# A change to a kernel

A Trainium2 kernel in raw Bass. Each change is traced through the code before it is run; then its result is given, and at the end why.

## The inputs

From the reference program:

~~~python
D_MODEL = 1024
BATCH = 1
SEQ = 256
DEPTH = 2
GRID_W = 64
CTX_LEN = 256
HEAD_DIM = 64
ROPE_FREQS = HEAD_DIM // 4
ROPE_THETA = 10000.0
ATTN_SCALE = HEAD_DIM ** -0.5
NEG_INF = -1e30
Q_BLOCK = 128
WINDOW = 128
A_HEADS = 8
A_KV = 2
W_HEADS = 8
W_KV = 2
HY_WIDTH = 512
HY_SHORT = 3
HY_BANDS = 16
HY_EMB = 1 + 2 * HY_BANDS
HY_HIDDEN = 64
HY_TARGET = 1e-2
HY_FAST_DECAY = 0.3
HY_SLOW_DECAY = 1.5
N_BRANCH = 3
N_GROUPS = 4
EXPERTS_PER_GROUP = 4
N_EXPERTS = N_GROUPS * EXPERTS_PER_GROUP
TOP_K = 2
D_EXPERT = 512
N_MOD = 6
EPS = 1e-6
IN_SPLITS = (A_HEADS * HEAD_DIM, A_KV * HEAD_DIM, A_KV * HEAD_DIM, 3 * HY_WIDTH,
             W_HEADS * HEAD_DIM, W_KV * HEAD_DIM, W_KV * HEAD_DIM, N_BRANCH * D_MODEL)
IN_OFFSETS = tuple(int(o) for o in np.cumsum(IN_SPLITS)[:-1])
D_IN = int(sum(IN_SPLITS))
F32 = jnp.float32
kernel_name = 'hybrid_flow_trunk'
~~~

The reference program's inputs, by name, type and shape:

~~~text
x: float32 [1, 256, 1024]
c: float32 [1, 1024]
ctx: float32 [1, 256, 1024]
c_ctx: float32 [1024]
ada_w: float32 [2, 1024, 6144]
ada_b: float32 [2, 6144]
norm1_g: float32 [2, 1024]
norm2_g: float32 [2, 1024]
w_in: float32 [2, 1024, 6144]
qk_g: float32 [2, 4, 64]
hy_short_w: float32 [2, 3, 1536]
hy_short_b: float32 [2, 1536]
hy_f_w1: float32 [2, 33, 64]
hy_f_b1: float32 [2, 64]
hy_f_freq: float32 [2, 64]
hy_f_w2: float32 [2, 64, 64]
hy_f_b2: float32 [2, 64]
hy_f_w3: float32 [2, 64, 1024]
hy_bias: float32 [2, 512]
sinks: float32 [2, 8]
w_branch: float32 [2, 3, 512, 1024]
w_out: float32 [2, 1024, 1024]
router_g_w: float32 [2, 1024, 4]
router_g_b: float32 [2, 4]
router_e_w: float32 [2, 1024, 16]
router_e_b: float32 [2, 16]
exp_w1: float32 [2, 16, 1024, 512]
exp_w3: float32 [2, 16, 1024, 512]
exp_w2: float32 [2, 16, 512, 1024]
~~~

## The kernel

This version passes the check below. Parts that the changes do not touch are left out, as marked.

~~~python
from contextlib import ExitStack
import numpy as np
import concourse.bass as bass
from concourse import mybir
F32 = mybir.dt.float32
F32R = mybir.dt.float32r
BF16 = mybir.dt.bfloat16
ALU = mybir.AluOpType
ACT = mybir.ActivationFunctionType
AX_X = mybir.AxisListType.X
P = 128
D = 1024
KD = D // P
SEQ = 256
LAYERS = 2
HD = 64
HEADS = 8
HW = 512
CH = HW // P
NEXP = 16
NGRP = 4
DE = 512
FE = DE // P
HID = 64
EMB = 33
SLOTS = 3
SLOT = KD * 512
TT = 4
EPS = 1e-6
BIG = 1e30
MAGIC = 12582912.0
TWO_PI = (6.28125, 0.0019350051879882812, 3.0199159819e-07)
PI_MAX = 3.1415925
def chained(engine, own, count):
    def link(ins, sem=None, value=None):
        if sem is None:
            count[0] += 1
            sem, value = own, count[0]
        ins.then_inc(sem, 1)
        engine.wait_ge(sem, value)
    return link
def tiles_of(l):
    return TT if l < LAYERS - 1 else 2
def attention_units(l):
    return [(kind, t, h) for kind in range(2) for t in range(tiles_of(l)) for h in range(HEADS)]
def keys_of(t):
    return (0, 1, 2, 3) if t < 2 else (2, 3)
LAG_PT, LAG_O = 2, 3
# ... lines 49 to 62 left out
R3_COLS = 9216
PARTS_COLS = 2 * D + TT * P
ALLB = tuple(range(8))
CAP = (112, 96)
FILTER_BANKS = tuple(range(6))
MOD_BANKS = (6, 7)
FILTER_SLOTS = (3, 5, 7, 9, 11)
WIDE = 96
SC_BANKS = (7, 5, 6)
OVER_AT = {(what, i): (2 * w + i % 2, i // 2) for w, what in enumerate(("H1", "H3")) for i in range(FE)}
def plan_fills():
    at, count, turn, per = {}, [0] * 8, {}, {}
    def add(key, banks):
        t = turn.get(banks, 0)
        turn[banks] = t + 1
        b = banks[t % len(banks)]
        at[key] = (b, count[b])
        count[b] += 1
    for l in range(LAYERS):
        T = tiles_of(l)
# ... lines 83 to 148 left out
        scatters = [(t, half) for t in range(T) for half in range(2)]
        for half in range(2):
            add((l, "GA0", half), (3 + half,))
        before = list(count)
        add((l, "ST"), (2,))
        add((l, "H1"), (0,))
        add((l, "H3"), (1,))
        for i, (t, half) in enumerate(scatters):
            add((l, "SC", t, half), SC_BANKS[i % 3:i % 3 + 1])
        for half in range(2):
            add((l, "GA", half), (3 + half,))
        for half in range(2):
# ... lines 161 to 164 left out
        for i, (t, half) in enumerate(scatters):
# ... lines 166 to 172 left out
        for what in ("QA", "KV", "QW"):
# ... lines 174 to 180 left out
        for half in range(2):
# ... lines 182 to 186 left out
def build(nc, x, c, ctx_in, c_ctx, ada_w, ada_b, norm1_g, norm2_g, w_in, qk_g, hy_short_w, hy_short_b, hy_f_w1,
# ... lines 188 to 190 left out
    fill_at, fills_per_expert = plan_fills()
# ... lines 192 to 194 left out
    for n, (key, _) in enumerate(loads):
        total[n % SLOTS] += 32 if key[1] == "KV" else 16
        loaded_at.append(total[n % SLOTS])
    with ExitStack() as stack:
        def sb(name, shape):
            return stack.enter_context(nc.sbuf_tensor(name, shape, F32))
        def sem(name):
            return stack.enter_context(nc.semaphore(name))
        ps = [stack.enter_context(nc.psum_tensor(f"bank{b}", [P, 512], F32)) for b in range(8)]
        X = sb("X", [P, TT, D])
        HT = sb("HT", [P, KD, TT * P])
        ring = sb("ring", [P, SLOTS, SLOT])
        R1 = sb("R1", [P, 12 * 512])
        R2 = sb("R2", [P, TT * D])
        with nc.sbuf_tensor("R3", [P, R3_COLS], F32) as R3:
            pass
        parts_r = stack.enter_context(nc.sbuf_tensor("parts_r", [P, PARTS_COLS], F32R))
        sb("R3_rest", [P, R3_COLS - PARTS_COLS])
        KSG = sb("KSG", [P, 5 * HW])
        YA = sb("YA", [P, 2, 512])
        TMP = sb("TMP", [P, 4, 512])
        ident = sb("ident", [P, P])
        ones = sb("ones", [P, P])
        ident_b = stack.enter_context(nc.sbuf_tensor("ident_b", [P, P], BF16))
        DF = sb("DF", [P, 2, 6 * P])
        IF = sb("IF", [P, 4, SEQ])
        ROPE = sb("ROPE", [P, 2, 2, HD])
        CG = sb("CG", [P, 3, 4, HD])
        SG = sb("SG", [P, 2, 4, HD])
        MASK = sb("MASK", [P, 2, SEQ])
        QKG = sb("QKG", [P, LAYERS, 4, HD])
        SINK = sb("SINK", [P, LAYERS, HEADS])
        NSINK = sb("NSINK", [P, LAYERS, HEADS])
        PR = sb("PR", [116, LAYERS, P])
        PC = sb("PC", [P, 116])
        CR = sb("CR", [16, P])
        CC = sb("CC", [P, 16])
        FP = sb("FP", [HID, LAYERS, 3])
        FW = sb("FW", [HID, LAYERS, 2, HID])
        MOD = sb("MOD", [P, 48, 2])
        AM = sb("AM", [P, 2, KD, 2])
        RW = sb("RW", [P, LAYERS, KD, 20])
        RB = sb("RB", [P, LAYERS, 20])
        FIRST = sb("FIRST", [P, 20])
        ST = sb("ST", [P, 64])
        HS = sb("HS", [P, 2, 4, HEADS])
        AT = sb("AT", [P, 2, 5, HEADS])
        NMX = sb("NMX", [P, 4])
        CMB = sb("CMB", [P, TT, NEXP])
        CE = sb("CE", [P, TT])
        TRI = sb("TRI", [P, P])
        IOTA = sb("IOTA", [P, P])
        POS = sb("POS", [P, TT, NEXP + 1])
        CMBX = sb("CMBX", [P, TT, NEXP + 1])
        PCOL = sb("PCOL", [P, TT])
        FLAG = stack.enter_context(nc.sbuf_tensor("FLAG", [P, 1], mybir.dt.int32))
        HALF = sb("HALF", [P, 16])
        KS = KSG[:, :].rearrange("p (m n) -> p m n", m=5)
        GB = KSG[:, 0:2 * D].rearrange("p (s d) -> p s d", s=2)
        UC = R1[:, :].rearrange("p (c n) -> p c n", c=12)
        MT = R1[:, 2048:6144].rearrange("p (k n) -> p k n", k=KD)
        GH = R1[:, 0:2048].rearrange("p (f n) -> p f n", f=FE)
        GM = [R1[:, 2048:2048 + 4 * c] for c in CAP]
        XN = R2[:, :].rearrange("p (t d) -> p t d", t=TT)
        YT = R2[:, :].rearrange("p (a c n) -> p a c n", a=2, c=CH)
        FACC = R2[:, :].rearrange("p (t d) -> p t d", t=TT)
        DEC = R3[:, 0:2048].rearrange("p (t h n) -> p t h n", t=2, h=2)
        W3 = R3[0:HID, 2048:3072]
        FH = R3[:, 3072:5120].rearrange("p (t h n) -> p t h n", t=2, h=2)
        FAB = R3[:, 5120:7168].rearrange("p (t h n) -> p t h n", t=2, h=2)
        FN = R3[:, 7168:7680]
        Z = R3[0:EMB, 7680:7936]
        FT = R3[0:HID, 7936:9216].rearrange("p (a n) -> p a n", a=5)
        QT = R3[:, 0:4096].rearrange("p (a c n) -> p a c n", a=2, c=4)
        KN = YA[:, :, :].rearrange("p a (b n) -> p (a b) n", b=2)
        KT = R3[:, 4096:5120].rearrange("p (a n) -> p a n", a=2)
        V = R3[:, 5120:6144].rearrange("p (t a n) -> p t a n", t=TT, a=2)
        QN = R3[:, 6144:8192].rearrange("p (t n) -> p t n", t=4)
        PB = R3[:, 6144:7680].rearrange("p (t n) -> p t n", t=3)
        PTB = R3[:, 7680:9216].rearrange("p (t n) -> p t n", t=3)
        RT = R3[:, 8448:9216].rearrange("p (a t n) -> p a t n", a=12, t=TT)
        S = R3[:, 2560:2816].bitcast(BF16).rearrange("p (t n) -> p t n", t=TT)
        XG = R3[:, 2816:3840].rearrange("p (k n) -> p k n", k=KD)
        YP = [parts_r[:, p * D:(p + 1) * D] for p in range(2)]
        STB = parts_r[:, 2 * D:2 * D + TT * P]
        TOK = [a.bitcast(BF16).rearrange("p (t d) -> p t d", t=TT)
               for a in (R3[:, 3840:5888], R3[:, 5888:7936], R1[:, 0:2048])]
        TOKR = R1[:, 2048:6144].rearrange("p (t d) -> p t d", t=TT)
        VT = R3[:, 0:2048].rearrange("p (t n) -> p t n", t=TT)
        YS = R3[:, 2048:6144].rearrange("p (s f n) -> p s f n", s=2, f=4)
        bank_full = [sem(f"bank_full{b}") for b in range(8)]
        bank_free = [sem(f"bank_free{b}") for b in range(8)]
# ... lines 287 to 293 left out
        dve_steps = sem("dve_steps")
# ... lines 295 to 321 left out
        places_ready = sem("places_ready")
        tok_high = sem("tok_high")
        tok_mid = sem("tok_mid")
        tok_low = sem("tok_low")
        y_rounded = sem("y_rounded")
        flag_ready = sem("flag_ready")
# ... lines 328 to 332 left out
        def bank(key):
            return ps[fill_at[key][0]]
        def wait_bank(eng, key, more=0):
            b, n = fill_at[key]
            if n:
                eng.wait_ge(bank_free[b], more + n)
        def wait_full(eng, key, more=0):
            b, n = fill_at[key]
            eng.wait_ge(bank_full[b], more + n + 1)
        def wait_read(eng, key, more=0):
            b, n = fill_at[key]
            eng.wait_ge(bank_free[b], more + n + 1)
        def turn(key, e, n):
            return e * fills_per_expert[(key[0], fill_at[key][0])] + n
        def wait_bank_e(eng, key, e):
            b, n = fill_at[key]
            eng.wait_ge(bank_free[b], turn(key, e, n))
        def wait_full_e(eng, key, e, back=0):
            b, n = fill_at[key]
            eng.wait_ge(bank_full[b], turn(key, e, n + 1 - back * fills_per_expert[(key[0], b)]))
        def wait_read_e(eng, key, e, back=0):
            b, n = fill_at[key]
            eng.wait_ge(bank_free[b], turn(key, e, n + 1 - back * fills_per_expert[(key[0], b)]))
        def over_bank(key, T):
            if key[0] == "Y":
                j = 2 * key[1] + key[2]
                return 4 + j % 4, j // 4, T // 2
            return (*OVER_AT[key], 2)
        def full(ins, key):
            ins.then_inc(bank_full[fill_at[key][0]], 1)
        def slot_of(key):
            return load_no[key] % SLOTS
        def wait_slot(eng, key, more=0):
            n = load_no[key]
            eng.wait_ge(slot_loaded[n % SLOTS], more + loaded_at[n])
        def slot(key):
            return ring[:, slot_of(key), :]
        def slot_kn(key):
            return slot(key).rearrange("p (k n) -> p k n", k=KD)
# ... lines 372 to 391 left out
        def row_no(l, norm, t):
            return (0 if l == 0 else TT + T0) + (TT if norm else 0) + t
        def tok_no(l, t, half):
            return (0 if l == 0 else 2 * T0) + 2 * t + half
        def residual_no(l, half, t):
            return (0 if l == 0 else 2 * T0) + 2 * t + half
        block = stack.enter_context(nc.Block())
        @block.sync
        def _(sp):
# ... lines 401 to 417 left out
            def expert_source(l, what, e):
                w = {"W1": exp_w1, "W3": exp_w3, "W2": exp_w2}[what]
                return w[l, e].rearrange("(k p) n -> p k n", p=P)
            def wait_free(l, n, more=None):
                if n < SLOTS:
                    return
                key, last = loads[n - SLOTS]
                wait_full(sp, last)
            for l in range(LAYERS):
                T = tiles_of(l)
# ... lines 428 to 493 left out
        def _(pool):
            link = chained(pool, pool_steps, [0])
            nc.gpsimd.memset(ones[:, :], 1.0).then_inc(ones_ready, 1)
            nc.gpsimd.memset(HALF[:, :], -0.5).then_inc(ones_ready, 1)
            pool.wait_ge(ones_ready, 2)
            def rms_rows(l, norm):
                for t in range(TT if not norm else tiles_of(l)):
                    i = row_no(l, norm, t)
                    pool.wait_ge(squares, i + 1)
                    link(nc.gpsimd.tensor_scalar(ST[:, 8 + t:9 + t], ST[:, t:t + 1], 1.0 / D, EPS, ALU.mult, ALU.add))
                    link(nc.gpsimd.tensor_tensor(ST[:, 16 + t:17 + t], ST[:, 8 + t:9 + t], HALF[:, 0:1], ALU.pow),
                                rstd_ready, i + 1)
            def rms_heads(l, what, t):
                i = proj[(l, what, t)]
                pool.wait_ge(head_sums, i + 1)
                link(nc.gpsimd.tensor_scalar(HS[:, i % 2, 1, :], HS[:, i % 2, 0, :], 1.0 / HD, EPS, ALU.mult, ALU.add))
                link(nc.gpsimd.tensor_tensor(HS[:, i % 2, 2, :], HS[:, i % 2, 1, :], HALF[:, 0:HEADS], ALU.pow),
                            head_rstd, i + 1)
            for l in range(LAYERS):
                rms_rows(l, 0)
                for what in ("QA", "KV", "QW"):
                    for t in range(TT if what == "KV" else tiles_of(l)):
                        rms_heads(l, what, t)
                rms_rows(l, 1)
                for t in range(tiles_of(l)):
                    for half in range(2):
                        cols = slice(512 * half, 512 * half + 512)
                        pool.wait_ge(tok_mid, tok_no(l, t, half) + 1)
                        link(nc.gpsimd.tensor_tensor(TOK[2][:, t, cols], TOKR[:, t, cols], TOK[1][:, t, cols],
                                                     ALU.subtract), tok_low, tok_no(l, t, half) + 1)
        @block.scalar
        def _(act):
            link = chained(act, act_steps, [0])
            def read(ins, key, more=0):
                b, n = fill_at[key]
                link(ins, bank_free[b], more + n + 1)
# ... lines 530 to 575 left out
            def norm_squares(l, norm):
                T = TT if not norm else tiles_of(l)
# ... lines 578 to 588 left out
            def head_square(l, what, t):
                i = proj[(l, what, t)]
                key = (l, what, t)
                wait_full(act, key)
                if what == "KV":
                    b = bank(key)
                    for kind in range(2):
                        link(nc.scalar.copy(V[:, t, kind, :], b[:, 256 * kind + 128:256 * kind + 256]))
                if i >= 2:
                    act.wait_ge(head_sums, i - 1)
                link(nc.scalar.activation(TMP[:, i % 2, :], bank(key)[:, :], ACT.Square), head_squares, i + 1)
            def copy_out(dst, key, src=None):
                wait_full(act, key)
                read(nc.scalar.copy(dst, bank(key)[:, :] if src is None else src), key)
            def copy_gates(l, which):
                for s in range(tiles_of(l) // 2):
                    for half in range(2):
                        copy_out(GB[:, s, 512 * half:512 * half + 512], (l, "GB", which, s, half))
            for l in range(LAYERS):
                T = tiles_of(l)
                N = T * P
# ... lines 610 to 696 left out
                C = CAP[l]
                for half in range(2):
                    key = (l, "GA0", half)
                    copy_out(XG[:, 4 * half:4 * half + 4, 0:C], key,
                             bank(key)[:, 0:4 * C].rearrange("p (k n) -> p k n", k=4))
                with act.Fori(0, NEXP) as e:
                    wait_full_e(act, (l, "H1"), e)
                    wait_read_e(act, (l, "H3"), e, back=1)
                    nc.scalar.activation(TMP[:, 0, 0:4 * C], bank((l, "H1"))[:, 0:4 * C], ACT.Silu) \
                        .then_inc(bank_free[fill_at[(l, "H1")][0]], 1)
                    for half in range(2):
                        key = (l, "GA", half)
                        wait_full_e(act, key, e)
                        nc.scalar.copy(XG[:, 4 * half:4 * half + 4, 0:C],
                                       bank(key)[:, 0:4 * C].rearrange("p (k n) -> p k n", k=4)) \
                            .then_inc(bank_free[fill_at[key][0]], 1)
                    for half in range(2):
                        key = (l, "Y", half)
                        wait_full_e(act, key, e)
                        nc.scalar.copy(YP[0][0:C, 512 * half:512 * half + 512], bank(key)[0:C, :]) \
                            .then_inc(y_rounded, 1)
                act.wait_ge(flag_ready, l + 1)
                over = act.value_load(FLAG[0:1, 0:1], min_val=0, max_val=1)
                with act.If(over > 0):
                    with act.Fori(0, NEXP) as e:
                        for i in range(FE):
# ... lines 723 to 726 left out
                            nc.scalar.activation(TMP[:, i % 2, 0:N], ps[b][:, 0:N], ACT.Silu) \
                                .then_inc(over_free[l][b], 1)
                    act.wait_ge(over_free[l][over_bank(("H3", FE - 1), T)[0]], NEXP * 2 + 1)
        @block.vector
        def _(dve):
            steps = [0]
            link = chained(dve, dve_steps, steps)
            tt, ts, stt = nc.vector.tensor_tensor, nc.vector.tensor_scalar, nc.vector.scalar_tensor_tensor
            def read(ins, key, more=0):
                b, n = fill_at[key]
                link(ins, bank_free[b], more + n + 1)
            def normalise_rows(l, norm):
                for t in range(TT if not norm else tiles_of(l)):
                    i = row_no(l, norm, t)
                    dve.wait_ge(rstd_ready, i + 1)
                    link(ts(XN[:, t, :], X[:, t, :], ST[:, 16 + t:17 + t], None, ALU.mult), rows_ready, i + 1)
            def modulate(l, norm):
                T = TT if not norm else tiles_of(l)
                for k in range(KD):
                    key = (l, "N2" if norm else "N1", k)
                    wait_full(dve, key)
                    for s in range(T // 2):
                        ins = ts(HT[:, k, SEQ * s:SEQ * s + SEQ], bank(key)[:, SEQ * s:SEQ * s + SEQ],
                                 AM[:, norm, k, s:s + 1], MOD[:, (24 if norm else 0) + k, s:s + 1], ALU.mult, ALU.add)
                        if s == T // 2 - 1:
                            read(ins, key)
                        else:
                            link(ins)
            def head_sum(l, what, t):
                i = proj[(l, what, t)]
                dve.wait_ge(head_squares, i + 1)
                sq = TMP[:, i % 2, :]
                if what == "KV":
                    sq = sq.rearrange("p (a n) -> p a n", a=2)[:, :, 0:P].rearrange("p a (h d) -> p a h d", d=HD)
                    dst = HS[:, i % 2, 0, 0:4].rearrange("p (a h) -> p a h", a=2)
                    link(nc.vector.memset(HS[:, i % 2, 0, 4:8], 1.0))
                else:
                    sq = sq.rearrange("p (h d) -> p h d", d=HD)
                    dst = HS[:, i % 2, 0, :]
                link(nc.vector.tensor_reduce(dst, sq, AX_X, ALU.add), head_sums, i + 1)
# ... lines 767 to 794 left out
                    def by_pair(a):
                        return a.rearrange("p (g r) d -> p g r d", g=2)
                    ins = tt(dst, by_pair(mid), cg.unsqueeze(1).to_broadcast([P, 2, 4, HD]), ALU.mult)
                else:
                    def by_pair(a):
                        return a
# ... lines 801 to 818 left out
            for l in range(LAYERS):
                T = tiles_of(l)
                N = T * P
# ... lines 822 to 825 left out
                    read(nc.vector.tensor_copy(CC[:, :], bank((l, "C"))[:, 0:16]), (l, "C"))
# ... lines 827 to 1007 left out
                def red(dst, src):
                    link(nc.vector.tensor_reduce(dst, src, AX_X, ALU.max))
                def op(dst, a, b, alu):
                    link(tt(dst, a, b, alu))
                def first_of_max(dst, src, best, weights, n):
                    op(dst, src, best.to_broadcast([P, T, n]), ALU.is_equal)
                    op(dst, dst, weights, ALU.mult)
                    red(RT[:, 11, 0:T, 0:1], dst)
                    op(dst, dst, RT[:, 11, 0:T, 0:1].to_broadcast([P, T, n]), ALU.is_equal)
# ... lines 1017 to 1051 left out
                C = CAP[l]
# ... lines 1053 to 1066 left out
                link(nc.vector.memset(FACC[:, 0:T, :], 0.0))
# ... lines 1068 to 1077 left out
                base = steps[0]
                with dve.Fori(0, NEXP) as e:
                    nc.vector.tensor_copy(PCOL[:, 0:T], POS[:, 0:T, bass.ds(e + 1, 1)].rearrange("p t a -> p (t a)")) \
                        .then_inc(dve_steps, 1)
                    dve.wait_ge(dve_steps, 2 * e + (base + 1))
                    wait_full_e(dve, (l, "ST"), e)
                    for t in range(T):
                        ins = ts(S[:, t, 0:C], IOTA[:, 0:C], PCOL[:, t:t + 1], None, ALU.is_equal)
                    ins.then_inc(places_ready, 1)
                    key = (l, "H3")
                    wait_full_e(dve, key, e)
                    wait_read_e(dve, (l, "H1"), e)
                    tt(GM[l], TMP[:, 0, 0:4 * C], bank(key)[:, 0:4 * C], ALU.mult) \
                        .then_inc(bank_free[fill_at[key][0]], 1)
# ... lines 1092 to 1094 left out
                    for t in range(T):
                        for half in range(2):
                            key = (l, "SC", t, half)
                            wait_full_e(dve, key, e)
                            cols = slice(512 * half, 512 * half + 512)
                            stt(FACC[:, t, cols], bank(key)[:, :], CE[:, t:t + 1], FACC[:, t, cols],
                                ALU.mult, ALU.add).then_inc(bank_free[fill_at[key][0]], 1)
                    key = (l, "ST")
                    nc.vector.tensor_copy(STB[0:C, 0:N], bank(key)[0:C, 0:N]).then_inc(bank_free[fill_at[key][0]], 1)
                    for half in range(2):
                        key = (l, "Y", half)
                        cols = slice(512 * half, 512 * half + 512)
                        dve.wait_ge(y_rounded, 2 * e + (2 * NEXP * l + half + 1))
                        tt(YP[1][0:C, cols], bank(key)[0:C, :], YP[0][0:C, cols].bitcast(F32), ALU.subtract) \
                            .then_inc(bank_free[fill_at[key][0]], 1)
                steps[0] = base + 2 * NEXP
                wait_read_e(dve, (l, "Y", 1), NEXP - 1)
# ... lines 1112 to 1150 left out
        def _(pe):
            mm = nc.tensor.matmul
            def product(key, dst, pairs):
                for i, (a, b) in enumerate(pairs):
                    ins = mm(dst, a, b, start=(i == 0), stop=(i == len(pairs) - 1))
                return ins
            def norm_transposes(l, norm):
                T = TT if not norm else tiles_of(l)
                for k in range(KD):
                    key = (l, "N2" if norm else "N1", k)
                    wait_bank(pe, key)
                    for t in range(T):
                        if k == 0:
                            pe.wait_ge(rows_ready, row_no(l, norm, t) + 1)
                        ins = nc.tensor.transpose(bank(key)[:, t * P:(t + 1) * P], XN[:, t, k * P:(k + 1) * P],
                                                  ident[:, :])
                    full(ins, key)
            def gate_rows(l, which):
                for s in range(tiles_of(l) // 2):
                    for half in range(2):
                        key = (l, "GB", which, s, half)
                        wait_bank(pe, key)
                        for q in range(4):
                            m = (40 if which else 16) + 4 * half + q
                            ins = mm(bank(key)[:, q * P:(q + 1) * P], MOD[:, m, s:s + 1].to_broadcast([P, P]),
                                     ident[:, :], start=True, stop=True)
                        full(ins, key)
            def token_rows(key, t):
                wait_bank(pe, key)
                w = slot_kn((key[0], key[1], 0))
                full(product(key, bank(key)[:, :], [(HT[:, k, t * P:(t + 1) * P], w[:, k, :]) for k in range(KD)]), key)
            def query_transposes(l, what, src_what, t):
                key = (l, what, t)
                pe.wait_ge(qk_ready, proj[(l, src_what, t)] + 1)
                wait_bank(pe, key)
                for h in range(4):
                    ins = nc.tensor.transpose(bank(key)[:, h * P:(h + 1) * P], QN[:, t, h * P:(h + 1) * P],
                                              ident[:, :])
                full(ins, key)
# ... lines 1190 to 1224 left out
            for l in range(LAYERS):
                T = tiles_of(l)
                N = T * P
# ... lines 1228 to 1393 left out
                C = CAP[l]
# ... lines 1395 to 1409 left out
                full(product(key, bank(key)[:, T * WIDE:(T + 1) * WIDE], [(ones[:, :], sel[:, u]) for u in range(T)]),
                     key)
                def gather(key):
                    for q in range(4):
                        k = 4 * key[2] + q
                        ins = product(key, bank(key)[:, q * C:(q + 1) * C],
                                      [(part[:, t, k * P:(k + 1) * P], S[:, t, 0:C]) for part in TOK
                                       for t in range(T)])
                    full(ins, key)
                def scatter(key):
                    _, _, t, half = key
                    full(product(key, bank(key)[:, :], [(STB[0:C, t * P:(t + 1) * P],
                                                         part[0:C, 512 * half:512 * half + 512]) for part in YP]), key)
                pe.wait_ge(places_ready, (NEXP + 1) * l + 1)
                pe.wait_ge(tok_low, tok_no(l, T - 1, 1) + 1)
                for half in range(2):
                    wait_bank(pe, (l, "GA0", half))
                    gather((l, "GA0", half))
                with pe.Fori(0, NEXP) as e:
                    key = (l, "ST")
# ... lines 1430 to 1433 left out
                    wait_read_e(pe, (l, "GA", 1), e, back=1)
                    for what, lk in (("H1", "W1"), ("H3", "W3")):
                        key = (l, what)
                        wait_slot(pe, (l, lk, 0), e * 16)
                        w = slot_kn((l, lk, 0))
                        wait_bank_e(pe, key, e)
                        for i in range(FE):
                            ins = product(key, bank(key)[:, i * C:(i + 1) * C],
                                          [(w[:, k, i * P:(i + 1) * P], XG[:, k, 0:C]) for k in range(KD)])
                        full(ins, key)
                    wait_read_e(pe, (l, "Y", 1), e, back=1)
                    wait_read_e(pe, (l, "ST"), e, back=1)
                    for t in range(T):
                        for half in range(2):
                            wait_bank_e(pe, (l, "SC", t, half), e)
                            scatter((l, "SC", t, half))
                    pe.wait_ge(places_ready, e + ((NEXP + 1) * l + 2))
                    for half in range(2):
                        wait_bank_e(pe, (l, "GA", half), e)
                        gather((l, "GA", half))
                    wait_slot(pe, (l, "W2", 0), e * 16)
                    w2 = slot((l, "W2", 0)).rearrange("p (k n) -> p k n", k=FE)
                    wait_read_e(pe, (l, "H3"), e)
                    gm = GM[l].rearrange("p (f n) -> p f n", f=FE)
                    for half in range(2):
                        key = (l, "Y", half)
                        wait_bank_e(pe, key, e)
                        full(product(key, bank(key)[0:C, :], [(gm[:, k, :], w2[:, k, 512 * half:512 * half + 512])
                                                              for k in range(FE)]), key)
                wait_read_e(pe, (l, "Y", 1), NEXP - 1)
                wait_read_e(pe, (l, "ST"), NEXP - 1)
                for t in range(T):
                    for half in range(2):
                        wait_bank(pe, (l, "SCL", t, half))
                        scatter((l, "SCL", t, half))
                pe.wait_ge(flag_ready, l + 1)
                over = pe.value_load(FLAG[0:1, 0:1], min_val=0, max_val=1)
                with pe.If(over > 0):
# ... lines 1472 to 1495 left out
EARLY = 3 + 11
LATE = 6 * LAYERS + 11 * (LAYERS - 1) + 7
# ... lines 1498 to 1513 left out
    pos = (np.arange(n) / (n - 1)).astype(np.float32)
# ... lines 1515 to 1528 left out
    first = np.concatenate([np.arange(4, 0, -1), np.arange(16, 0, -1)])
# ... lines 1530 to 1532 left out
_INS = ["x", "c", "ctx", "c_ctx", "ada_w", "ada_b", "norm1_g", "norm2_g", "w_in", "qk_g", "hy_short_w", "hy_short_b",
        "hy_f_w1", "hy_f_b1", "hy_f_freq", "hy_f_w2", "hy_f_b2", "hy_f_w3", "hy_bias", "sinks", "w_branch", "w_out",
        "router_g_w", "router_g_b", "router_e_w", "router_e_b", "exp_w1", "exp_w3", "exp_w2"]
def kernel(**inputs):
# ... lines 1537 to 1542 left out
    for name, a in data.items():
        arrays[f"in_{name}"] = a
        args.append(nc.dram_tensor(f"in_{name}", a.shape, mybir.dt.from_np(a.dtype), kind="ExternalInput").ap())
    args.append(nc.dram_tensor("out_0", (1, SEQ, D), F32, kind="ExternalOutput").ap())
# ... lines 1547 to 1550 left out
~~~

## The check

Each version is built for the chip and then run in the instruction-level simulator with its race detector on. The run must end, and the outputs must be finite and agree with the reference within bounds. A version can fail by a data race, a semaphore race, a deadlock, NaN or inf, wrong values, a read of memory that it has not written, or a refusal by the build. The simulator fills memory that was never written with NaN and refuses most reads of bytes that still belong to an earlier tile.

## Change 1, to the kernel above

~~~diff
--- before.py
+++ after.py
@@ -60,16 +60,27 @@
         if 0 <= j < len(units) and units[j][2] == HEADS - 1:
             steps.append(("YAT", *units[j][:2]))
     return steps
-R3_COLS = 9216
-PARTS_COLS = 2 * D + TT * P
+CHUNK = 512
+CHUNKS = 3 * SLOT // CHUNK
+BUFS = 4
 ALLB = tuple(range(8))
 CAP = (112, 96)
+PARTS_COLS = 2 * (D + (KD + FE) * max(CAP) + BUFS * CHUNK) + TT * P
 FILTER_BANKS = tuple(range(6))
 MOD_BANKS = (6, 7)
 FILTER_SLOTS = (3, 5, 7, 9, 11)
 WIDE = 96
 SC_BANKS = (7, 5, 6)
 OVER_AT = {(what, i): (2 * w + i % 2, i // 2) for w, what in enumerate(("H1", "H3")) for i in range(FE)}
+def by_pool(c):
+    return c % BUFS == BUFS - 1
+def split_count(c):
+    p = (c + 1) // BUFS
+    return c + 1 - p, p
+ENDS = {CHUNKS // 3 - 1: ("H1",), 2 * CHUNKS // 3 - 1: ("H3",), CHUNKS - 2: ("Y", 0), CHUNKS - 1: ("Y", 1)}
+USED = CHUNKS - len(ENDS)
+def used_count(c):
+    return len([i for i in range(c + 1) if i not in ENDS])
 def plan_fills():
     at, count, turn, per = {}, [0] * 8, {}, {}
     def add(key, banks):
@@ -147,16 +158,16 @@
                 add((l, "TK", t, half), ALLB)
         add((l, "RANK"), ALLB)
         scatters = [(t, half) for t in range(T) for half in range(2)]
-        for half in range(2):
-            add((l, "GA0", half), (3 + half,))
+        add((l, "GA0", 0), (3,))
         before = list(count)
+        add((l, "GA", 1), (4,))
         add((l, "ST"), (2,))
         add((l, "H1"), (0,))
         add((l, "H3"), (1,))
         for i, (t, half) in enumerate(scatters):
             add((l, "SC", t, half), SC_BANKS[i % 3:i % 3 + 1])
-        for half in range(2):
-            add((l, "GA", half), (3 + half,))
+        add((l, "GA", 0), (3,))
+        add((l, "GT"), (2,))
         for half in range(2):
             add((l, "Y", half), (5 + half,))
         for b in range(8):
@@ -206,10 +217,9 @@
         ring = sb("ring", [P, SLOTS, SLOT])
         R1 = sb("R1", [P, 12 * 512])
         R2 = sb("R2", [P, TT * D])
-        with nc.sbuf_tensor("R3", [P, R3_COLS], F32) as R3:
+        with nc.sbuf_tensor("R3", [P, PARTS_COLS], F32) as R3:
             pass
         parts_r = stack.enter_context(nc.sbuf_tensor("parts_r", [P, PARTS_COLS], F32R))
-        sb("R3_rest", [P, R3_COLS - PARTS_COLS])
         KSG = sb("KSG", [P, 5 * HW])
         YA = sb("YA", [P, 2, 512])
         TMP = sb("TMP", [P, 4, 512])
@@ -254,7 +264,6 @@
         UC = R1[:, :].rearrange("p (c n) -> p c n", c=12)
         MT = R1[:, 2048:6144].rearrange("p (k n) -> p k n", k=KD)
         GH = R1[:, 0:2048].rearrange("p (f n) -> p f n", f=FE)
-        GM = [R1[:, 2048:2048 + 4 * c] for c in CAP]
         XN = R2[:, :].rearrange("p (t d) -> p t d", t=TT)
         YT = R2[:, :].rearrange("p (a c n) -> p a c n", a=2, c=CH)
         FACC = R2[:, :].rearrange("p (t d) -> p t d", t=TT)
@@ -273,13 +282,20 @@
         PB = R3[:, 6144:7680].rearrange("p (t n) -> p t n", t=3)
         PTB = R3[:, 7680:9216].rearrange("p (t n) -> p t n", t=3)
         RT = R3[:, 8448:9216].rearrange("p (a t n) -> p a t n", a=12, t=TT)
-        S = R3[:, 2560:2816].bitcast(BF16).rearrange("p (t n) -> p t n", t=TT)
-        XG = R3[:, 2816:3840].rearrange("p (k n) -> p k n", k=KD)
+        S = YA[:, 0, 0:256].bitcast(BF16).rearrange("p (t n) -> p t n", t=TT)
         YP = [parts_r[:, p * D:(p + 1) * D] for p in range(2)]
         STB = parts_r[:, 2 * D:2 * D + TT * P]
-        TOK = [a.bitcast(BF16).rearrange("p (t d) -> p t d", t=TT)
-               for a in (R3[:, 3840:5888], R3[:, 5888:7936], R1[:, 0:2048])]
-        TOKR = R1[:, 2048:6144].rearrange("p (t d) -> p t d", t=TT)
+        pos, XGP, GTP = 2 * D + TT * P, [], []
+        for p in range(2):
+            XGP.append(parts_r[:, pos:pos + KD * max(CAP)].rearrange("p (k n) -> p k n", k=KD))
+            pos += KD * max(CAP)
+        for p in range(2):
+            GTP.append(parts_r[:, pos:pos + FE * max(CAP)].rearrange("p (k n) -> p k n", k=FE))
+            pos += FE * max(CAP)
+        WP = parts_r[:, pos:PARTS_COLS].rearrange("p (b a n) -> p b a n", b=BUFS, a=2)
+        GM = TMP[:, 1, :]
+        TOK = [R1[:, 2048 * i:2048 * i + 2048].bitcast(BF16).rearrange("p (t d) -> p t d", t=TT) for i in range(3)]
+        TOKR = R2[:, :].rearrange("p (t d) -> p t d", t=TT)
         VT = R3[:, 0:2048].rearrange("p (t n) -> p t n", t=TT)
         YS = R3[:, 2048:6144].rearrange("p (s f n) -> p s f n", s=2, f=4)
         bank_full = [sem(f"bank_full{b}") for b in range(8)]
@@ -323,6 +339,12 @@
         tok_high = sem("tok_high")
         tok_mid = sem("tok_mid")
         tok_low = sem("tok_low")
+        chunk_high = sem("chunk_high")
+        chunk_low = sem("chunk_low")
+        chunk_low_pool = sem("chunk_low_pool")
+        chunk_used = sem("chunk_used")
+        x_rounded = sem("x_rounded")
+        g_rounded = sem("g_rounded")
         y_rounded = sem("y_rounded")
         flag_ready = sem("flag_ready")
         over_full = [[sem(f"over_full{l}_{b}") for b in range(8)] for l in range(LAYERS)]
@@ -391,6 +413,12 @@
                 seqs[(l, s)] = len(seqs)
         def row_no(l, norm, t):
             return (0 if l == 0 else TT + T0) + (TT if norm else 0) + t
+        def chunk_source(l, c):
+            what = ("W1", "W3", "W2")[c // 8]
+            return slot((l, what, 0))[:, CHUNK * (c % 8):CHUNK * (c % 8) + CHUNK]
+        def split_low(nc_engine, l, c):
+            src, b = chunk_source(l, c), c % BUFS
+            return nc_engine.tensor_tensor(WP[:, b, 1, :], src, WP[:, b, 0, :].bitcast(F32), ALU.subtract)
         def tok_no(l, t, half):
             return (0 if l == 0 else 2 * T0) + 2 * t + half
         def residual_no(l, half, t):
@@ -521,6 +549,10 @@
                         pool.wait_ge(tok_mid, tok_no(l, t, half) + 1)
                         link(nc.gpsimd.tensor_tensor(TOK[2][:, t, cols], TOKR[:, t, cols], TOK[1][:, t, cols],
                                                      ALU.subtract), tok_low, tok_no(l, t, half) + 1)
+                with pool.Fori(0, NEXP) as e:
+                    for c in range(BUFS - 1, CHUNKS, BUFS):
+                        pool.wait_ge(chunk_high, e * CHUNKS + (CHUNKS * NEXP * l + c + 1))
+                        split_low(nc.gpsimd, l, c).then_inc(chunk_low_pool, 1)
         @block.scalar
         def _(act):
             link = chained(act, act_steps, [0])
@@ -604,6 +636,7 @@
                 for s in range(tiles_of(l) // 2):
                     for half in range(2):
                         copy_out(GB[:, s, 512 * half:512 * half + 512], (l, "GB", which, s, half))
+            act.sem_inc(chunk_used, 1)
             for l in range(LAYERS):
                 T = tiles_of(l)
                 N = T * P
@@ -695,21 +728,46 @@
                         wait_read(act, (l, "TK", t, half))
                         link(nc.scalar.copy(TOK[1][:, t, cols], TOKR[:, t, cols]), tok_mid, tok_no(l, t, half) + 1)
                 C = CAP[l]
-                for half in range(2):
-                    key = (l, "GA0", half)
-                    copy_out(XG[:, 4 * half:4 * half + 4, 0:C], key,
-                             bank(key)[:, 0:4 * C].rearrange("p (k n) -> p k n", k=4))
+                key = (l, "GA0", 0)
+                wait_full(act, key)
+                nx, ny = (2 * NEXP + 1) * l, 2 * NEXP * l
+                link(nc.scalar.copy(XGP[0][:, 0:4, 0:C], bank(key)[:, 0:4 * C].rearrange("p (k n) -> p k n", k=4)),
+                     x_rounded, nx + 1)
+                def high(c, e):
+                    if c % 8 == 0:
+                        wait_slot(act, (l, ("W1", "W3", "W2")[c // 8], 0), e * 16)
+                    before = (c - BUFS) % CHUNKS
+                    back = int(c < BUFS)
+                    if before in ENDS:
+                        wait_full_e(act, (l, *ENDS[before]), e, back=back)
+                    elif back:
+                        act.wait_ge(chunk_used, e * USED + (USED * NEXP * l + 1))
+                    else:
+                        act.wait_ge(chunk_used, e * USED + (USED * NEXP * l + 1 + used_count(before)))
+                    nc.scalar.copy(WP[:, c % BUFS, 0, :], chunk_source(l, c)).then_inc(chunk_high, 1)
+                def round_rows(half, e):
+                    key = (l, "GA", half)
+                    wait_full_e(act, key, e)
+                    nc.scalar.copy(XGP[0][:, 4 * half:4 * half + 4, 0:C],
+                                   bank(key)[:, 0:4 * C].rearrange("p (k n) -> p k n", k=4)).then_inc(x_rounded, 1)
+                act.wait_ge(flag_ready, l + 1)
                 with act.Fori(0, NEXP) as e:
-                    wait_full_e(act, (l, "H1"), e)
-                    wait_read_e(act, (l, "H3"), e, back=1)
-                    nc.scalar.activation(TMP[:, 0, 0:4 * C], bank((l, "H1"))[:, 0:4 * C], ACT.Silu) \
-                        .then_inc(bank_free[fill_at[(l, "H1")][0]], 1)
-                    for half in range(2):
-                        key = (l, "GA", half)
-                        wait_full_e(act, key, e)
-                        nc.scalar.copy(XG[:, 4 * half:4 * half + 4, 0:C],
-                                       bank(key)[:, 0:4 * C].rearrange("p (k n) -> p k n", k=4)) \
-                            .then_inc(bank_free[fill_at[key][0]], 1)
+                    for chunk in range(CHUNKS):
+                        high(chunk, e)
+                        if chunk == 1:
+                            round_rows(1, e)
+                        if chunk == 11:
+                            wait_full_e(act, (l, "H1"), e)
+                            wait_read_e(act, (l, "H3"), e, back=1)
+                            nc.scalar.activation(TMP[0:C, 0, :], bank((l, "H1"))[0:C, :], ACT.Silu) \
+                                .then_inc(bank_free[fill_at[(l, "H1")][0]], 1)
+                        if chunk == 19:
+                            round_rows(0, e)
+                            key = (l, "GT")
+                            wait_full_e(act, key, e)
+                            nc.scalar.copy(GTP[0][:, :, 0:C],
+                                           bank(key)[:, 0:4 * C].rearrange("p (k n) -> p k n", k=4)) \
+                                .then_inc(g_rounded, 1)
                     for half in range(2):
                         key = (l, "Y", half)
                         wait_full_e(act, key, e)
@@ -1064,6 +1122,7 @@
                 link(ts(POS[:, 0:T, 0:NEXP], rk, -1.0, None, ALU.add))
                 link(tt(CMB[:, 0:T, :], CMB[:, 0:T, :], far, ALU.mult))
                 link(ts(FLAG[:, :], ST[:, 40:41], float(C), None, ALU.is_gt), flag_ready, l + 1)
+                dve.wait_ge(tok_low, tok_no(l, T - 1, 1) + 1)
                 link(nc.vector.memset(FACC[:, 0:T, :], 0.0))
                 for part in YP:
                     link(ts(part, FACC[:, 0, :], 0.0, None, ALU.add))
@@ -1075,8 +1134,23 @@
                         link(ins)
                     else:
                         link(ins, places_ready, places + 1)
+                nx, ny = (2 * NEXP + 1) * l, 2 * NEXP * l
+                def rows_low(key, n):
+                    k0 = 4 * key[2]
+                    dve.wait_ge(x_rounded, n)
+                    return tt(XGP[1][:, k0:k0 + 4, 0:C], bank(key)[:, 0:4 * C].rearrange("p (k n) -> p k n", k=4),
+                              XGP[0][:, k0:k0 + 4, 0:C].bitcast(F32), ALU.subtract)
+                def low(c, e):
+                    dve.wait_ge(chunk_high, e * CHUNKS + (CHUNKS * NEXP * l + c + 1))
+                    split_low(nc.vector, l, c).then_inc(chunk_low, 1)
+                read(rows_low((l, "GA0", 0), nx + 1), (l, "GA0", 0))
                 base = steps[0]
                 with dve.Fori(0, NEXP) as e:
+                    low(0, e)
+                    low(1, e)
+                    key = (l, "GA", 1)
+                    rows_low(key, 2 * e + (nx + 2)).then_inc(bank_free[fill_at[key][0]], 1)
+                    low(2, e)
                     nc.vector.tensor_copy(PCOL[:, 0:T], POS[:, 0:T, bass.ds(e + 1, 1)].rearrange("p t a -> p (t a)")) \
                         .then_inc(dve_steps, 1)
                     dve.wait_ge(dve_steps, 2 * e + (base + 1))
@@ -1084,27 +1158,46 @@
                     for t in range(T):
                         ins = ts(S[:, t, 0:C], IOTA[:, 0:C], PCOL[:, t:t + 1], None, ALU.is_equal)
                     ins.then_inc(places_ready, 1)
-                    key = (l, "H3")
-                    wait_full_e(dve, key, e)
-                    wait_read_e(dve, (l, "H1"), e)
-                    tt(GM[l], TMP[:, 0, 0:4 * C], bank(key)[:, 0:4 * C], ALU.mult) \
-                        .then_inc(bank_free[fill_at[key][0]], 1)
                     nc.vector.tensor_copy(CE[:, 0:T], CMBX[:, 0:T, bass.ds(e, 1)].rearrange("p t a -> p (t a)")) \
                         .then_inc(dve_steps, 1)
                     dve.wait_ge(dve_steps, 2 * e + (base + 2))
-                    for t in range(T):
-                        for half in range(2):
-                            key = (l, "SC", t, half)
+                    scatters = [(t, half) for t in range(T) for half in range(2)]
+                    for c in range(BUFS, CHUNKS):
+                        if not by_pool(c):
+                            low(c, e)
+                        if c % 2 and (c - 3) // 2 < len(scatters):
+                            t, half = scatters[(c - 3) // 2]
+                            if c == BUFS + 1:
+                                turns = ((0, 0), (t, half))
+                            else:
+                                turns = ((t, half),)
+                            for t, half in turns:
+                                key = (l, "SC", t, half)
+                                wait_full_e(dve, key, e)
+                                cols = slice(512 * half, 512 * half + 512)
+                                stt(FACC[:, t, cols], bank(key)[:, :], CE[:, t:t + 1], FACC[:, t, cols],
+                                    ALU.mult, ALU.add).then_inc(bank_free[fill_at[key][0]], 1)
+                        if c == 17:
+                            key = (l, "ST")
+                            wait_full_e(dve, (l, "SC", T - 1, 1), e)
+                            nc.vector.tensor_copy(STB[0:C, 0:N], bank(key)[0:C, 0:N]) \
+                                .then_inc(bank_free[fill_at[key][0]], 1)
+                            key = (l, "H3")
                             wait_full_e(dve, key, e)
-                            cols = slice(512 * half, 512 * half + 512)
-                            stt(FACC[:, t, cols], bank(key)[:, :], CE[:, t:t + 1], FACC[:, t, cols],
-                                ALU.mult, ALU.add).then_inc(bank_free[fill_at[key][0]], 1)
-                    key = (l, "ST")
-                    nc.vector.tensor_copy(STB[0:C, 0:N], bank(key)[0:C, 0:N]).then_inc(bank_free[fill_at[key][0]], 1)
+                            wait_read_e(dve, (l, "H1"), e)
+                            tt(GM[0:C, :], TMP[0:C, 0, :], bank(key)[0:C, :], ALU.mult) \
+                                .then_inc(bank_free[fill_at[key][0]], 1)
+                        if c == 19:
+                            key = (l, "GA", 0)
+                            rows_low(key, 2 * e + (nx + 3)).then_inc(bank_free[fill_at[key][0]], 1)
+                            key = (l, "GT")
+                            dve.wait_ge(g_rounded, e + (NEXP * l + 1))
+                            tt(GTP[1][:, :, 0:C], bank(key)[:, 0:4 * C].rearrange("p (k n) -> p k n", k=4),
+                               GTP[0][:, :, 0:C].bitcast(F32), ALU.subtract).then_inc(bank_free[fill_at[key][0]], 1)
                     for half in range(2):
                         key = (l, "Y", half)
                         cols = slice(512 * half, 512 * half + 512)
-                        dve.wait_ge(y_rounded, 2 * e + (2 * NEXP * l + half + 1))
+                        dve.wait_ge(y_rounded, 2 * e + (ny + half + 1))
                         tt(YP[1][0:C, cols], bank(key)[0:C, :], YP[0][0:C, cols].bitcast(F32), ALU.subtract) \
                             .then_inc(bank_free[fill_at[key][0]], 1)
                 steps[0] = base + 2 * NEXP
@@ -1422,44 +1515,66 @@
                                                          part[0:C, 512 * half:512 * half + 512]) for part in YP]), key)
                 pe.wait_ge(places_ready, (NEXP + 1) * l + 1)
                 pe.wait_ge(tok_low, tok_no(l, T - 1, 1) + 1)
-                for half in range(2):
-                    wait_bank(pe, (l, "GA0", half))
-                    gather((l, "GA0", half))
+                wait_bank(pe, (l, "GA0", 0))
+                gather((l, "GA0", 0))
+                def three(dst, a, b, first, last):
+                    for i, (p, q) in enumerate(((0, 0), (1, 0), (0, 1))):
+                        ins = mm(dst, a[p], b[:, q, :], start=(first and i == 0), stop=(last and i == 2))
+                    return ins
                 with pe.Fori(0, NEXP) as e:
+                    pe.wait_ge(places_ready, e + ((NEXP + 1) * l + 1))
+                    wait_bank_e(pe, (l, "GA", 1), e)
+                    gather((l, "GA", 1))
                     key = (l, "ST")
                     wait_bank_e(pe, key, e)
                     for t in range(T):
                         ins = mm(bank(key)[0:C, t * P:(t + 1) * P], S[:, t, 0:C], ident_b[:, :], start=True, stop=True)
                     full(ins, key)
-                    wait_read_e(pe, (l, "GA", 1), e, back=1)
-                    for what, lk in (("H1", "W1"), ("H3", "W3")):
-                        key = (l, what)
-                        wait_slot(pe, (l, lk, 0), e * 16)
-                        w = slot_kn((l, lk, 0))
-                        wait_bank_e(pe, key, e)
-                        for i in range(FE):
-                            ins = product(key, bank(key)[:, i * C:(i + 1) * C],
-                                          [(w[:, k, i * P:(i + 1) * P], XG[:, k, 0:C]) for k in range(KD)])
-                        full(ins, key)
-                    wait_read_e(pe, (l, "Y", 1), e, back=1)
-                    wait_read_e(pe, (l, "ST"), e, back=1)
-                    for t in range(T):
-                        for half in range(2):
-                            wait_bank_e(pe, (l, "SC", t, half), e)
-                            scatter((l, "SC", t, half))
-                    pe.wait_ge(places_ready, e + ((NEXP + 1) * l + 2))
-                    for half in range(2):
-                        wait_bank_e(pe, (l, "GA", half), e)
-                        gather((l, "GA", half))
-                    wait_slot(pe, (l, "W2", 0), e * 16)
-                    w2 = slot((l, "W2", 0)).rearrange("p (k n) -> p k n", k=FE)
-                    wait_read_e(pe, (l, "H3"), e)
-                    gm = GM[l].rearrange("p (f n) -> p f n", f=FE)
-                    for half in range(2):
-                        key = (l, "Y", half)
-                        wait_bank_e(pe, key, e)
-                        full(product(key, bank(key)[0:C, :], [(gm[:, k, :], w2[:, k, 512 * half:512 * half + 512])
-                                                              for k in range(FE)]), key)
+                    wait_read_e(pe, (l, "GA", 0), e, back=1)
+                    for c in range(CHUNKS):
+                        k = c % 8
+                        if c < 16:
+                            key, first, last = (l, "H1" if c < 8 else "H3"), k == 0, k == 7
+                            if c == 4:
+                                wait_read_e(pe, (l, "GA", 1), e)
+                            a = [XGP[p][:, k, 0:C] for p in range(2)]
+                        else:
+                            key, k = (l, "Y", k % 2), k // 2
+                            first, last = k == 0, k == FE - 1
+                            if c == 16:
+                                wait_read_e(pe, (l, "GT"), e)
+                            a = [GTP[p][:, k, 0:C] for p in range(2)]
+                        if first:
+                            wait_bank_e(pe, key, e)
+                        d, n = split_count(c)
+                        dn, pn = split_count(CHUNKS - 1)
+                        if by_pool(c):
+                            pe.wait_ge(chunk_low_pool, e * pn + (pn * NEXP * l + n))
+                        else:
+                            pe.wait_ge(chunk_low, e * dn + (dn * NEXP * l + d))
+                        ins = three(bank(key)[0:C, :], a, WP[:, c % BUFS], first, last)
+                        if last:
+                            full(ins, key)
+                        else:
+                            ins.then_inc(chunk_used, 1)
+                        if c == 1:
+                            wait_read_e(pe, (l, "Y", 1), e, back=1)
+                            wait_read_e(pe, (l, "GT"), e, back=1)
+                        if c % 2 and c // 2 < 2 * T:
+                            sc = (l, "SC", c // 4, c // 2 % 2)
+                            wait_bank_e(pe, sc, e)
+                            scatter(sc)
+                        if c == 15:
+                            pe.wait_ge(places_ready, e + ((NEXP + 1) * l + 2))
+                            wait_bank_e(pe, (l, "GA", 0), e)
+                            gather((l, "GA", 0))
+                            key = (l, "GT")
+                            wait_read_e(pe, (l, "H3"), e)
+                            wait_bank_e(pe, key, e)
+                            for i in range(FE):
+                                ins = mm(bank(key)[:, i * C:(i + 1) * C], GM[0:C, i * P:(i + 1) * P],
+                                         ident[0:C, 0:C], start=True, stop=True)
+                            full(ins, key)
                 wait_read_e(pe, (l, "Y", 1), NEXP - 1)
                 wait_read_e(pe, (l, "ST"), NEXP - 1)
                 for t in range(T):
~~~

### Trace

1. Hunks in diff order.
- Constants: `R3_COLS` is removed. New are `CHUNK`, `CHUNKS` = 24, `BUFS` = 4, a larger `PARTS_COLS`, `by_pool`, `split_count`, `ENDS` and `used_count`.
- `plan_fills`: GA0 keeps only half 0 (bank 3). GA 1 (bank 4) moves first, and GT joins ST in bank 2.
- Buffers: `R3` and `parts_r` get one size. `S` moves to `YA`, `TOK` to `R1`, `TOKR` to `R2`, `GM` to `TMP`. `XGP`, `GTP` and `WP` are new in `parts_r`.
- Six semaphores and the helpers `chunk_source` and `split_low`.
- Pool: low parts of every fourth chunk.
- Scalar: `sem_inc(chunk_used)`, `high`, `round_rows`, GT rounding.
- Vector: a `tok_low` wait, `rows_low`, `low`, a reordered expert loop.
- PE: `three`, a chunk loop, interleaved scatters, GT transposes.

2. Space. `PARTS_COLS` = 2*(1024 + 12*112 + 4*512) + 512 = 9344, against 9216, so +512 bytes.
- Large buffers: X 16384, HT 16384, ring 49152, R1 24576, R2 16384, parts_r 37376, KSG 10240, YA 4096, TMP 8192: 182784.
- ident, ones, ident_b, DF, IF, ROPE, CG, SG, MASK and QKG add 21760: 204544.
- SINK through AM (SINK, NSINK, PR, PC, CR, CC, FP, FW, MOD, AM) add 3752: 208296.
- RW through HALF add 4292: 212588.

The Trainium skill's SBUF page gives about 208 KiB usable, 212992 bytes. Rounding each tensor to 32 bytes adds about 150, which still fits.

3. Layout in `parts_r`: YP 0–2048, STB to 2560, XGP to 4352, GTP to 5248, WP to 9344. Does WP overlap the live router scratch `RT` (8448–9216)? WP buffer 3 starts at 8320, so yes. Its first writer is `high(3)`, after `act.wait_ge(flag_ready, l + 1)`. The FLAG instruction follows the uses of `far` and `rk` on the linked Vector chain. Part of the router is left out, but the wait covers what precedes FLAG. XGP[0] is written after GA0 is full, which is after `places_ready`.

4. `TOKR` now lies on `XN` and `FACC`. The N2 transposes that read XN precede TK on PE, and matmuls complete in order. FACC's memset would overwrite TOKR while Pool reads it; the added `dve.wait_ge(tok_low, tok_no(l, T - 1, 1) + 1)` stands directly in front. TOK in R1 replaces regions that TOK[2] and TOKR already held. The TK writers are partly left out.

5. Weight layout. W1 and W3 slots are (k=8, n=512), so chunk k is row block k. W2 is (4, 1024), so chunk c%8 is block k//2, half k%2, as in `key, k = (l, "Y", k % 2), k // 2`. `three` gives hi·hi + lo·hi + hi·lo into `[0:C, 512]`, one bank. GM is [C, 512]; its matmul with `ident[0:C, 0:C]` gives [128, C] at columns i*C. Shapes agree for C = 112 and 96.

6. Chunk counts. DVE does 18 per expert, Pool 6 (3, 7, …, 23). `split_count(23)` = (18, 6). PE at c=3 waits Pool ≥ 1; at c=4 it waits DVE ≥ 4, and chunk 4 is DVE's fourth. In layer 1 the bases are 288 and 96, the totals of layer 0.

7. `chunk_used`: does the start increment make a wait ambiguous? The first wait is ≥1, and PE cannot increment before chunk 0 has been copied. high(4) waits 1+1 = 2, chunk 0 used. high(11): before = 7, so H1 full. At e=1, high(0) waits 21, all twenty uses of e=0; high(2) waits Y0 full and high(3) Y1 full of e=0. Layer 1 starts at 321. Every wait names a fixed set of increments.

8. WP reuse by the low halves. DVE and Pool write buffer b only after `chunk_high` c, which Scalar issues after the use of c-4. PE's wait for low includes high by the same chain. Ring slots: the last chunk of each matrix ends with H1, H3 or Y1 full, so those fulls cover all three new readers. The SP wait lines are partly left out.

9. XGP. `x_rounded` in layer l starts at 33l: GA0 gives +1, then per expert GA 1 gives 2e+2 and GA 0 gives 2e+3, in Scalar's order at chunks 1 and 19. GA 1 of expert e follows all of e-1 on PE, so overwriting k 4..7 is safe. GA 0 follows chunk 15, the last reader of k 0..3. PE reads k=0 after `wait_read_e(pe, (l, "GA", 0), e, back=1)`; at e=0 bank 3's fill is one per expert, so this means GA0 read. Chunk 4 waits for GA 1.

10. S. Expert e's S serves GA 1 and ST; DVE overwrites it after ST is full. At c=15 PE waits `places_ready` ≥ e+17l+2 for the next S. The last trip uses POS column 16, as the +1 offset already requires.

11. Deadlock, T=4. PE scatters index j at c=2j+1; DVE reads 0 and 1 at c=5, then j at 2j+3. Index 3 (bank 7, PE c=7) needs index 0 read, at DVE c=5 after low(5), which needs chunk 1 used. Index 7 at PE c=15 needs index 4 read, at DVE c=11. DVE at c=17 needs high(17), hence chunk 13 used; index 7 is issued before the c=15 block. DVE then reads ST and H3, which releases GT. Scalar at chunk 19 has H3 full, then GA 0 and GT; DVE at c=19 waits only for these and frees GT for PE c=16. Y0 in bank 5 needs index 7 read, done at c=17. No cycle. With T=2, indices 0..3 fall at PE c=1..7 and DVE c=5, 5, 7, 9, again without a cycle.

12. STB and YP. STB is overwritten after SC(T-1, 1) is full, the last scatter. The scatters of e+1 wait for Y1 and GT read; bank 2's count at GT includes the ST copy. Half 0 of YP[1] is signalled on bank 5, while the first scatter waits on bank 6, but the Y1 subtraction comes later on DVE, which the Trainium skill's TensorE page calls strict FIFO. CE is set before the first stt of the trip.

13. PSUM sharing. Scalar and DVE both read GA, GT and Y banks; the skill's PSUM page makes simultaneous reads a collision. `x_rounded`, `g_rounded` and `y_rounded` put DVE second, and only DVE frees the bank. H1 is read by Scalar alone, H3 by DVE alone. Pool's new operands are all in SBUF.

14. TMP. Silu in TMP 0 waits for the previous H3 read. GM in TMP 1 is rewritten after the next H3 full, later on PE than the transposes. Rows beyond C are never read.

15. Forecast: no fault follows from the printed lines. The riskiest new access is the four-buffer WP reuse, closed by the waits on `chunk_used` and `ENDS` in `high`. Remaining doubt lies in Pool writing F32R, the tight space and the unseen TK and SP lines. The version is expected to pass.

Verdict before the run: it passes the check (chance of passing: 75 in 100).

### Result

The version passed the check.

## Why change 1 passed

A near version failed with a data race:

~~~text
RaceCondition: Single-core race (core 0)
WRITE(R2) without proper synchronization with prior op READ(R2) which is Pool instruction #48, but this WRITE is only synchronized with Pool instructions through #47.
Prior Instruction I-429 :  PL TensorTensor wait:S[tok_mid]>=1 out=[dt.bfloat16@R1_set+8192:[[12288, 128], [1, 512]]] in=[dt.float32@R2_set:[[4096, 128], [1, 512]], dt.bfloat16@R1_set+4096:[[12288, 128], [1, 512]]] op=AluOpType.subtract  update:S[tok_low]++1
Current Instruction I-3733 : DVE Memset wait:S[flag_ready]>=1 out=[dt.float32@R2_set:[[4096, 128], [1, 4096]]] mode=Const constant=0  update:S[dve_steps]++1
~~~

From that version to this one:

~~~diff
--- before.py
+++ after.py
@@ -1123,4 +1123,5 @@
                 link(tt(CMB[:, 0:T, :], CMB[:, 0:T, :], far, ALU.mult))
                 link(ts(FLAG[:, :], ST[:, 40:41], float(C), None, ALU.is_gt), flag_ready, l + 1)
+                dve.wait_ge(tok_low, tok_no(l, T - 1, 1) + 1)
                 link(nc.vector.memset(FACC[:, 0:T, :], 0.0))
                 for part in YP:
~~~

The easiest place to break is the move of `TOKR` from `R1` to `R2[:, :].rearrange("p (t d) -> p t d", t=TT)`, the bytes of `FACC`. Pool reads `TOKR` to form `TOK[2]`, and Vector then clears the same bytes with `nc.vector.memset(FACC[:, 0:T, :], 0.0)`. In the kernel before the change `TOKR` lay in `R1`, so the two never met.

Two engines are ordered only by a semaphore. The line that keeps it right is `dve.wait_ge(tok_low, tok_no(l, T - 1, 1) + 1)`, directly before the memset: it waits for the last Pool subtraction that reads `TOKR` in the layer, 8 of them in layer 0.

The near version lacks only that line. Its message names exactly this pair: the Pool subtraction I-429 reading `R2` and updating `tok_low`, and the Vector memset I-3733 writing all 4096 columns of `R2`, waiting on `flag_ready` only and synchronized with Pool through #47, one short of #48. The rule comes from the skill's overview page: engines synchronize only through semaphores.

The other risk, reuse of the four `WP` buffers, is held by the waits on `chunk_used` and on the `ENDS` banks in `high`.

On a chip. No chip run of this version is shown, and a pass in the simulator leaves that open.

The trace in hindsight. The forecast was right. Step 4 decided it: it names Pool's read of TOKR against the FACC memset and the added `tok_low` wait, exactly the near version's fault. Step 15 ranked `WP` reuse as riskier; its waits also close on recounting.

One detail of step 9 is false: with `k = c % 8`, chunk 15 reads k = 7, and the last reader of k 0..3 is chunk 11. GA 0 follows both on PE, so the step's conclusion stands. The space total of 212588 bytes, the 18 and 6 low chunks, the 20 uses per expert and the scatter indices all recount.

Steps 3, 4 and 8 leaned partly on left-out router, TK and SP lines. The pass settles for the checker the doubts about Pool writing F32R, the tight space and those unseen lines.

To carry over. When a scratch view is moved onto another buffer's bytes, list every engine that still reads the view and check that the next writer of those bytes waits for the last such read, not only for its own inputs.
